# A change to a kernel

A Trainium2 kernel in raw Bass. Each change is traced through the code before it is run; then its result is given, and at the end why.

## The inputs

From the reference program:

~~~python
D_MODEL = 1024
BATCH = 1
SEQ = 512
DEPTH = 2
GRID_W = 64
CTX_LEN = 256
HEAD_DIM = 64
N_GROUPS = 4
GROUP_WIDTH = D_MODEL // N_GROUPS
MIX_WIDTH = N_GROUPS * GROUP_WIDTH
N_HEADS = GROUP_WIDTH // HEAD_DIM
N_KV_HEADS = N_HEADS // 2
KV_WIDTH = N_KV_HEADS * HEAD_DIM
WIN = 128
BLOCK = 128
NA_ROWS = 8
NA_COLS = 16
HGRN_CHUNK = 64
D_FF = 256 * ((8 * D_MODEL // 3 + 255) // 256)
CONV_W = 3
ROPE_BASE = 10000.0
ALPHA = (2 * DEPTH) ** 0.25
BETA = (8 * DEPTH) ** -0.25
EPS = 1e-6
IN_SPLIT = (GROUP_WIDTH, KV_WIDTH, KV_WIDTH,
            GROUP_WIDTH, KV_WIDTH, KV_WIDTH,
            GROUP_WIDTH, GROUP_WIDTH, GROUP_WIDTH, GROUP_WIDTH, GROUP_WIDTH,
            GROUP_WIDTH, GROUP_WIDTH, GROUP_WIDTH)
IN_WIDTH = sum(IN_SPLIT)
kernel_name = 'hybrid_parallel_groups_dit_block'
_drawn_inputs = setup_inputs
def setup_inputs(seed: int = 0) -> dict:
    key = jax.random.key(seed)
    ks = jax.random.split(key, 19)
    f32 = jnp.float32
    nrm = lambda k, shape, s: jax.random.normal(k, shape, f32) * s
    return {
        'x': nrm(ks[0], (BATCH, SEQ, D_MODEL), 1.0),
        'c': nrm(ks[1], (BATCH, D_MODEL), 1.0),
        'ctx': nrm(ks[2], (BATCH, CTX_LEN, D_MODEL), 1.0),
        'c_ctx': nrm(ks[3], (D_MODEL,), 1.0),
        'w_mod': nrm(ks[4], (DEPTH, D_MODEL, 6 * D_MODEL), 0.5 * D_MODEL ** -0.5),
        'b_mod': nrm(ks[5], (DEPTH, 6 * D_MODEL), 0.02),
        'w_in': nrm(ks[6], (DEPTH, D_MODEL, IN_WIDTH), D_MODEL ** -0.5),
        'w_out': nrm(ks[7], (DEPTH, MIX_WIDTH, D_MODEL), BETA * MIX_WIDTH ** -0.5),
        'ln_g': 1.0 + nrm(ks[8], (DEPTH, 2, D_MODEL), 0.02),
        'ln_b': nrm(ks[9], (DEPTH, 2, D_MODEL), 0.02),
        'attn_sink': nrm(ks[10], (DEPTH, N_HEADS), 1.0),
        'qk_norm': 1.0 + nrm(ks[11], (DEPTH, 2, HEAD_DIM), 0.02),
        'hgrn_lb_logits': nrm(ks[12], (2, DEPTH, GROUP_WIDTH), 1.0),
        'hgrn_onorm': 1.0 + nrm(ks[13], (DEPTH, GROUP_WIDTH), 0.02),
        'na_rpb': nrm(ks[14], (DEPTH, N_HEADS, 2 * NA_ROWS - 1, 2 * NA_COLS - 1), 0.1),
        'ffn_w_up': nrm(ks[15], (DEPTH, D_MODEL, 2 * D_FF), D_MODEL ** -0.5),
        'ffn_conv_w': nrm(ks[16], (DEPTH, CONV_W, 2 * D_FF), CONV_W ** -0.5),
        'ffn_conv_b': nrm(ks[17], (DEPTH, 2 * D_FF), 0.02),
        'ffn_w_down': nrm(ks[18], (DEPTH, D_FF, D_MODEL), BETA * D_FF ** -0.5),
    }
def setup_inputs(seed=0):
    import zlib
    import numpy as np
    out = dict(_drawn_inputs(seed))
    spreads = {}
    factors = {'ctx': 6.257,
     'c_ctx': 2.754,
     'b_mod': 5.721,
     'attn_sink': 64.0,
     'qk_norm': 8.0,
     'hgrn_lb_logits': 8.0,
     'hgrn_onorm': 47.695,
     'na_rpb': 64.0,
     'ffn_conv_b': 8.0}
    for name, (base, spread) in spreads.items():
        noise = np.random.default_rng([zlib.crc32(name.encode()), seed]).standard_normal(out[name].shape)
        drawn = base * np.exp(spread * noise) if base else spread * noise
        out[name] = jnp.asarray(drawn.astype(out[name].dtype))
    for name, factor in factors.items():
        out[name] = (out[name] * factor).astype(out[name].dtype)
    return out
~~~

## The kernel

This version passes the check below. Parts that the changes do not touch are left out, as marked.

~~~python
import concourse.bass as bass
from concourse import mybir
from contextlib import ExitStack
import math
D_MODEL, SEQ, CTX, DEPTH = 1024, 512, 256, 2
P = 128
KT = D_MODEL // P
TOK = SEQ + CTX
NLT, NCT = SEQ // P, CTX // P
NT = NLT + NCT
HEADS, HD = 4, 64
D_FF = 256 * ((8 * D_MODEL // 3 + 255) // 256)
FT = D_FF // P
# ... lines 14 to 16 left out
NEG = -1e30
LEVELS = 7
GRID_W, NA_ROWS, NA_COLS = 64, 8, 16
BIAS_ROWS = 2 * NA_ROWS - 2
SLOT = 2048
RING = 3
ACT_LEVELS = 2
KDN = 4
DN_GROUPS = -(-FT // KDN)
QA, KVA, QB, KVB, QC, IC, FCF, FCB, GC, QD, KD, VD = range(12)
FEATURE = (QC, FCF, FCB, QD, KD)
LATENT_ONLY = (QA, QB, QC, GC, QD)
MOD_FIRST = 8
def slot_parts(l, s):
    ctx = l + 1 < DEPTH or s not in LATENT_ONLY
# ... lines 32 to 55 stand in the diff
    m = units + 1 - first
# ... lines 57 to 69 stand in the diff
            u.append(("up", l, j, 0))
            for _ in range(mods_behind(j)):
# ... lines 72 to 77 left out
STREAM = list(dict.fromkeys(USES))
# ... lines 79 to 88 stand in the diff
        holder[place] = n
# ... lines 90 to 103 stand in the diff
    with stack:
        H = sb("H", NT * D_MODEL)
        X = sb("X", KT * TOK)
        U = sb("U", 21504)
        W = sb("W", 9984)
        WR = sb("WR", RING * SLOT)
# ... lines 110 to 116 left out
        XH = nc.alloc_sbuf_tensor_at("XH", [P, KT * TOK], f32r, offset=starts["X"])
        XL = nc.alloc_sbuf_tensor_at("XL", [P, KT * TOK], f32r, offset=starts["U"] + 4 * FT * TOK)
        EU = nc.alloc_sbuf_tensor_at("EU", [P, 21504], f32r, offset=starts["U"])
# ... lines 120 to 125 stand in the diff
        x3 = X[:, :].rearrange("p (k t) -> p k t", k=KT)
        xh3 = XH[:, :].rearrange("p (k t) -> p k t", k=KT)
        xl3 = XL[:, :].rearrange("p (k t) -> p k t", k=KT)
        whole = lambda e: (e[:, 0:2 * TOK], e[:, 2 * TOK:ENTRY])
# ... lines 130 to 162 left out
        pick = SC[:, 99:101]
# ... lines 164 to 170 stand in the diff
        rss = ST[:, 220:236]
# ... lines 172 to 192 left out
        lnp_of = lambda m: W[:, 1536:3584] if m % 2 else U[:, FT * TOK - 2048:FT * TOK]
# ... lines 194 to 202 left out
        nsink = ST[:, 236:244].rearrange("p (l h) -> p l h", l=DEPTH)
# ... lines 204 to 210 stand in the diff
        e_lb = sem("e_lb")
        halves = sem("halves")
        bias_in = sem("bias_in")
        ln_in = sem("ln_in")
# ... lines 215 to 223 left out
        tp_lat = sem("tp_lat")
# ... lines 225 to 230 stand in the diff
        xc_low = sem("xc_low")
        h_scaled = sem("h_scaled")
        h_ready = sem("h_ready")
        folded = sem("folded")
        x_lat = sem("x_lat")
        x_ctx = sem("x_ctx")
# ... lines 237 to 241 left out
        acts_low = sem("acts_low")
        rows_low = sem("rows_low")
        tile_used = sem("tile_used")
        job_sum = sem("job_sum")
        job_act = sem("job_act")
        roped = sem("roped")
        rot_tp = sem("rot_tp")
# ... lines 249 to 286 left out
        acc_sum = sem("acc_sum")
# ... lines 288 to 291 left out
        ln_done = sem("ln_done")
# ... lines 293 to 305 left out
        jobs = []
# ... lines 307 to 329 left out
        jobs_of = [[j for j in jobs if j.l == l] for l in range(DEPTH)]
        own_of = [[j for j in js if j.at is None] for js in jobs_of]
# ... lines 332 to 369 left out
        beside = {}
# ... lines 371 to 442 left out
        for key in STREAM:
# ... lines 444 to 468 left out
        ctx_before = [KT * sum(s[2] for s in stages[:m]) for m in range(5)]
        res = [(l, i) for l in range(DEPTH) for i in range(2)]
        tiles_before = [sum(tiles(l) for l, _ in res[:m]) for m in range(5)]
        def ga_before(m):
            return sum(4 if has_ctx(l) else 2 for l, _ in res[:m])
        def rope_end(l):
            return sum(j.rope for j in jobs if j.l <= l)
# ... lines 476 to 489 left out
        k_tiles = [[] for _ in res]
        n_q = n_used = 0
        for m, (l, i) in enumerate(res):
            total = FT if i else KT
            for n in range(2):
                single = KT - 4 if i == 0 else (FT - 2, FT - 6)[n]
                for k in range(total):
# ... lines 497 to 504 left out
                    q.key = ("down" if i else "out", l, n, k // KDN)
                    q.entry = entries[i][q.i % len(entries[i])]
# ... lines 507 to 517 stand in the diff
        def wait_all(eng, *pairs):
# ... lines 519 to 523 left out
        def unit_end(l):
            us = [u for u in units if u.l <= l]
            return len(us), sum(u.out for u in us), sum(u.state for u in us)
# ... lines 527 to 533 stand in the diff
            return bank(2 + n % 4)
        def lat_bank(m, k):
            return bank((0, 1, 6, 7)[k % 4] if m == 0 else (4 if m % 2 else 6) + k % 2)
        def ctx_bank(m, k):
            return bank((6, 6, 4)[m] + k % 2, 256)
        restored = [tiles(0), NLT, NLT]
        def restored_by(m):
            return sum(restored[:m])
# ... lines 542 to 547 left out
        def _(sp):
            for dst, src in ((PR[:, 0:1312], params), (CN[:, :], consts), (W[:, 0:2 * LEVELS * 64], masks)):
# ... lines 550 to 571 stand in the diff
                    rows = slice(32 * (k % 4), 32 * (k % 4) + 32)
                    mm = pe.matmul(mod_bank(n)[rows, 0:256], cond[:, k, :], wk[:, k, :],
# ... lines 574 to 587 left out
                mm.then_inc(mod_sum, 1)
# ... lines 589 to 595 stand in the diff
                    pe.wait_ge(xd_raw if k % 2 else x_raw, (k - 4) // 2 + 1)
                for t in range(NLT):
                    if m > 0 and k == 0:
                        pe.wait_ge(ln_done, tiles_before[m - 1] + t + 1)
# ... lines 600 to 606 stand in the diff
                    pe.wait_ge(freed, count + k - 1)
                if m > 0 and k == 0:
                    pe.wait_ge(ln_done, tiles_before[m])
                for t in range(NCT):
                    mm = pe.transpose(ctx_bank(m, k)[:, t * P:(t + 1) * P], h3[:, NLT + t, k * P:(k + 1) * P], ident)
                mm.then_inc(tp_ctx, 1)
# ... lines 613 to 622 left out
            def turn_all(m):
                for k in range(KT + 1):
                    if k < KT:
# ... lines 626 to 631 stand in the diff
                        n = MOD_FIRST + j.mac - 1
# ... lines 633 to 661 stand in the diff
                        pe.wait_ge(roped, q.r + 1)
# ... lines 663 to 913 left out
        def _(act):
# ... lines 915 to 923 left out
            def copy_mod(n):
# ... lines 925 to 927 left out
# ... lines 928 to 946 stand in the diff
                            act.wait_ge(x_val, KT * l + k + 1)
                            act.activation(xh3[:, k, 0:SEQ], xv[:, k % 2, :], ACT.Copy).then_inc(x_high, 1)
                        if with_ctx and k >= 1:
                            act.wait_ge(xc_val, k)
                            act.activation(xh3[:, k - 1, SEQ:TOK], xvc[:, (k - 1) % 2, :], ACT.Copy).then_inc(xc_high, 1)
            def take_projections(l, js):
# ... lines 953 to 959 stand in the diff
                        act.wait_ge(job_sum, j.sum)
                        ps3 = bank(j.bank).rearrange("p (i c) -> p i c", i=2)
                        if j.kind == "feat":
                            lo, hi = (0, SEQ) if j.b == 0 else (SEQ, TOK)
# ... lines 964 to 966 left out
                        elif j.rope:
# ... lines 968 to 970 left out
                            if j.r >= 3:
                                act.wait_ge(roped, j.r - 2)
                            ins = act.activation(raw[:, j.r % 3, :], bank(j.bank), ACT.Copy)
                        else:
# ... lines 975 to 980 stand in the diff
                        tb = bank(7)
                        cols = slice(q.a * 256, q.a * 256 + 256)
# ... lines 983 to 987 left out
            def hgrn(l):
                us = units_of[l]
                act.preload_act_table_set("natural_log_exp_and_others")
                for i in range(-3, len(us)):
# ... lines 992 to 995 left out
                    if 0 <= i + 2 < len(us):
# ... lines 997 to 1006 left out
                        if u.out:
# ... lines 1008 to 1015 left out
                            act.activation(E[:, 1:8, :], E[:, 1:8, :], ACT.Exp, scale=-1.0)
# ... lines 1017 to 1028 stand in the diff
                    for c in chunks_at[l, i]:
                        if c.eng != "act":
                            continue
                        act.wait_ge(p_tp, c.index + 1)
# ... lines 1033 to 1062 left out
            def gates(m):
                l, i = res[m]
                def take_gates(v):
                    for hf in range(2):
                        act.wait_ge(ga_sum, ga_before(m) + 2 * v + hf + 1)
                        act.activation(gav[:, v, hf * 512:(hf + 1) * 512], bank(2 + hf), ACT.Copy).then_inc(ga_in, 1)
                if i == 0:
                    wait_all(act, (o_norm, quads_end(l)), (pt_act, copies_end(l)[0]))
                    act.dma_start(lnp_of(m), ln_rows[m].partition_broadcast(P)).then_inc(ln_in, 16)
                else:
                    act.wait_ge(up_sum, 2 * FT * (l + 1))
                for q in k_tiles[m]:
# ... lines 1075 to 1080 stand in the diff
                        take_gates(1)
                    if q.k % KDN == 0:
                        act.wait_ge(w_arrived[PLAN[SLOT_AT[q.key]][0]], 16 * PLAN[SLOT_AT[q.key]][1])
# ... lines 1084 to 1094 left out
                for t in range(tiles(l)):
                    b = bnb[:, t, :]
                    if m < 3:
                        act.wait_ge(rstd_ready, tiles_before[m] + t + 1)
                        step(act.activation(b[:, 15:16], b[:, 12:13], ACT.Copy, scale=b[:, 14:15]))
# ... lines 1100 to 1105 stand in the diff
                    jg = FT * l + j
# ... lines 1107 to 1109 left out
                    act.activation(sl[jg % 2][:, 0:n], at[jg % 2][:, 0:n], ACT.Silu).then_inc(gate_ready, 1)
# ... lines 1111 to 1139 left out
        def _(dve):
# ... lines 1141 to 1170 left out
            step(dve.memset(sel[64:P, 1:2], 1.0))
# ... lines 1172 to 1178 stand in the diff
                for k in range(KT):
# ... lines 1180 to 1191 left out
            def mod_out(l, i, src):
# ... lines 1193 to 1195 left out
                if 4 <= i < 8 or 16 <= i < 20:
                    step(dve.tensor_tensor(o, s3, b, ALU.add))
                    dve.tensor_scalar(o, o, 1.0, None, ALU.add).then_inc(mod_done, 1)
                else:
# ... lines 1200 to 1209 stand in the diff
                shift = lambda k, v: mod3[:, l, j0 + k, v:v + 1]
                if m == 0:
                    dve.wait_ge(mod_done, MOD_FIRST)
# ... lines 1213 to 1227 stand in the diff
                        dve.wait_ge(tp_lat, KT * m + k + 1)
# ... lines 1229 to 1542 left out
            def residual(m):
# ... lines 1544 to 1559 left out
                for n in range(2):
                    low_parts(k_tiles[m][:ahead] if n == 0 else k_tiles[m][ahead:])
                    for t in range(nt):
                        job = n * nt + t
# ... lines 1564 to 1570 stand in the diff
                                fold_norm(m)
                            else:
                                dve.wait_ge(ln_in, 16 * (m + 1))
                        dve.wait_ge(acc_sum, 2 * tb + job + 1)
# ... lines 1575 to 1631 left out
        def _(pool):
# ... lines 1633 to 1639 left out
            def head_roots(js):
                for j in js:
                    if j.rope and j.slot in (QB, KVB):
# ... lines 1643 to 1647 left out
                        ins.then_inc(root_ready, 1)
# ... lines 1649 to 1657 stand in the diff
                        u = us[i + 3]
                        f = cz[u.d][:, u.b, u.t * P:(u.t + 1) * P]
                        y = YB[u.g % 2]
                        pool.wait_ge(e_in, 8 * l + 4 * u.d + (2 if u.t < NLT else 0) + u.b + 1)
# ... lines 1662 to 1669 left out
                    if 0 <= i + 1 < len(us):
# ... lines 1671 to 1682 left out
                        if u.out:
# ... lines 1684 to 1690 stand in the diff
                step(pool.tensor_scalar(ross[:, 0:n], ross[:, 0:n], 1.0 / HD, EPS, ALU.mult, ALU.add))
# ... lines 1692 to 1697 stand in the diff
# ... lines 1698 to 1712 left out
            def low_part(u):
                pool.wait_ge(w_high, u.c + 1)
# ... lines 1715 to 1729 stand in the diff
# ... lines 1730 to 1739 left out
                for j in range(FT):
# ... lines 1741 to 1746 left out
                    if j < restored[2 * l]:
                        restore(2 * l, j)
# ... lines 1749 to 1754 stand in the diff
# ... lines 1755 to 1773 left out
        late = (np.arange(P) % (2 * h)) >= h
# ... lines 1775 to 1777 left out
def kernel(x, c, ctx, c_ctx, w_mod, b_mod, w_in, w_out, ln_g, ln_b, attn_sink, qk_norm, hgrn_lb_logits,
# ... lines 1779 to 1782 left out
    A = np.asarray
# ... lines 1784 to 1787 left out
    weights = np.zeros((len(STREAM), P, SLOT), f)
    for n, (kind, l, i, g) in enumerate(STREAM):
        if kind == "up":
            w = w_up[l].reshape(KT, P, 2, FT, P)[:, :, :, i, :].transpose(1, 0, 2, 3)
        elif kind in ("mod", "in"):
# ... lines 1793 to 1806 left out
    params = np.concatenate([q.reshape(P, -1) for q in (
        cv, per(A(b_mod)), per(conv), lbl, every(A(qk_norm)), every(A(hgrn_onorm)), every(A(attn_sink)),
        np.stack([per(A(ln_g).reshape(2 * DEPTH, D_MODEL)), per(A(ln_b).reshape(2 * DEPTH, D_MODEL))], 2))], 1)
    rpb = A(na_rpb)
    bias = np.full((DEPTH, 2, GRID_W, HEADS, BIAS_ROWS, GRID_W), NEG, f)
# ... lines 1812 to 1816 left out
    bias = bias.reshape(DEPTH, P, HEADS, BIAS_ROWS * GRID_W)
    ln_rows = np.concatenate([A(ln_g), A(ln_b)], -1).reshape(2 * DEPTH, 2 * D_MODEL)
# ... lines 1819 to 1822 left out
# ... lines 1823 to 1828 stand in the diff
~~~

## The check

Each version is built for the chip and then run in the instruction-level simulator with its race detector on. The run must end, and the outputs must be finite and agree with the reference within bounds. A version can fail by a data race, a semaphore race, a deadlock, NaN or inf, wrong values, a read of memory that it has not written, or a refusal by the build. The simulator fills memory that was never written with NaN and refuses most reads of bytes that still belong to an earlier tile.

## Change 1, to the kernel above

~~~diff
--- before.py
+++ after.py
@@ -32,24 +32,21 @@
     if s in (FCF, FCB):
         return [("feat", b, w) for w in (1, 0) for b in range(2)]
     if s in FEATURE:
-        return [("feat", b, w) for b in range(2) for w in range(1 + ctx)]
+        return [("feat", b, w) for w in range(1 + ctx) for b in range(2)]
     return [("tok", p, 0) for p in range(2 + ctx)]
+ORDER = (QC, GC, IC, FCF, FCB, QA, KVA, QB, KVB, VD, QD, KD)
+PIECES = 4
 def mixer_jobs(l):
     whole = lambda s: [(("in", l, s, 0), p) for p in slot_parts(l, s)]
     gate = whole(FCF)
     own = whole(QC) + whole(GC) + whole(IC)
     extra = [(("mod", 0, i, 0), ("mod", i, 0)) for i in range(MOD_FIRST, 24)] if l == 0 else []
-    mixed, n = [], len(own)
-    for k, part in enumerate(own):
+    mixed, n = own[:1], len(own) - 1
+    for k, part in enumerate(own[1:]):
         mixed += [part] + extra[k * len(extra) // n:(k + 1) * len(extra) // n]
     mixed += gate[:2]
     back = whole(FCB)
-    turned = [p for s in (QA, KVA, QB, KVB) for p in whole(s)]
-    plain = [p for s in (QD, KD, VD) for p in whole(s)]
-    rest = turned[:3]
-    for k in range(len(turned) - 3):
-        rest += [plain[k], turned[k + 3]]
-    rest += plain[len(turned) - 3:]
+    rest = [p for s in ORDER[5:] for p in whole(s)]
     beside = {-2: gate[2:3], -1: gate[3:4], 0: back[:2], 1: back[2:3], 2: back[3:4]}
     units = 4 * NT
     first = 3
@@ -57,13 +54,36 @@
     for i in range(m):
         beside[first + i] = rest[i * len(rest) // m:(i + 1) * len(rest) // m]
     return mixed, beside
+def weight_splits(l):
+    own, beside = mixer_jobs(l)
+    first = {}
+    for i in sorted(beside):
+        for key, _ in beside[i]:
+            first.setdefault(ORDER.index(key[2]), i)
+    behind, late = {}, {}
+    starts = [n for n, (key, _) in enumerate(own) if key[0] == "in"]
+    for at in range(4):
+        opening = [n for n in starts if own[n][0][2] == ORDER[at]][0] + (at == 0)
+        behind[opening] = at + 1
+    for at in range(5, len(ORDER)):
+        begin = first[at - 1]
+        for q in range(PIECES):
+            late.setdefault(begin + (1, 2, 2, 3)[q], []).append((at, q))
+    return behind, late
 def mods_behind(j):
     return 0 if j == 0 else 2 if j < 4 else 1
 def uses():
     u = [("mod", 0, i, 0) for i in range(MOD_FIRST)]
     for l in range(DEPTH):
         own, beside = mixer_jobs(l)
-        u += [key for key, _ in own] + [key for i in sorted(beside) for key, _ in beside[i]]
+        behind, late = weight_splits(l)
+        for n, (key, _) in enumerate(own):
+            u.append(key)
+            if n in behind:
+                u.append(("in", l, ORDER[behind[n]], 0))
+        for i in range(-2, 4 * NT + 1):
+            u += [("in", l, ORDER[at], 0) for at, _ in late.get(i, [])]
+            u += [key for key, _ in beside[i]]
         u += [("out", l, n, g) for n in range(2) for g in range(KT // KDN)]
         nxt = list(range(24)) if l + 1 < DEPTH else []
         for j in range(FT):
@@ -79,10 +99,12 @@
 SLOT_AT = {key: n for n, key in enumerate(STREAM)}
 def ring_plan():
     final = {key: n for n, key in enumerate(USES)}
-    holder, count, plan = [None] * RING, [0] * RING, []
+    places = RING + 1
+    holder, count, plan = [None] * places, [0] * places, []
     for n, key in enumerate(STREAM):
         kind, l = key[:2]
-        free = range(1 if kind in ("up", "down") or (kind == "mod" and l > 0) else 0, RING)
+        inner = kind in ("up", "down") or l > 0 and (kind == "mod" or key == ("in", l, QC, 0))
+        free = range(1 if inner else 0, places if kind == "mod" and l == 0 else RING)
         place = min(free, key=lambda p: -1 if holder[p] is None else final[STREAM[holder[p]]])
         count[place] += 1
         plan.append((place, count[place], holder[place]))
@@ -90,14 +112,14 @@
     return plan
 PLAN = ring_plan()
 ENTRY = 2 * TOK + 2 * 512
-def hybrid_backbone(nc, weights, x, ctx_in, consts, masks, params, bias_d, ln_rows, out):
+def hybrid_backbone(nc, weights, x, ctx_in, consts, masks, params, bias_d, ln_rows, kept, out):
     f32, u8 = mybir.dt.float32, mybir.dt.uint8
     f32r = mybir.dt.float32r
     ALU, ACT, AX = mybir.AluOpType, mybir.ActivationFunctionType, mybir.AxisListType.X
     stack = ExitStack()
     starts = {}
     def sb(name, cols, dt=f32):
-        starts[name] = nc.sbuf_base
+        starts[name] = -(-nc.sbuf_base // 32) * 32
         return stack.enter_context(nc.sbuf_tensor(name, [P, cols], dt))
     def sem(name):
         return stack.enter_context(nc.semaphore(name))
@@ -120,6 +142,8 @@
         EV = nc.alloc_sbuf_tensor_at("EV", [P, 2 * TOK], f32r, offset=starts["W"] + 4 * 1536)
         EW = nc.alloc_sbuf_tensor_at("EW", [P, 2 * ENTRY], f32r, offset=starts["W"] + 4 * 6656)
         WS = nc.alloc_sbuf_tensor_at("WS", [P, 2 * SLOT], f32r, offset=starts["W"] + 4 * 7680)
+        HL = nc.alloc_sbuf_tensor_at("HL", [P, NT * D_MODEL], f32r, offset=starts["H"])
+        WL = nc.alloc_sbuf_tensor_at("WL", [P, RING * SLOT], f32r, offset=starts["WR"])
         def bank(n, cols=512):
             return PS[n // 2][:, (n % 2) * 512:(n % 2) * 512 + cols]
         h3 = H[:, :].rearrange("p (t d) -> p t d", t=NT)
@@ -164,7 +188,28 @@
         zcol = SC[:, 101:102]
         mhalf = SC[:, 64:64 + 32]
         mod3 = MOD[:, :].rearrange("p (l j v) -> p l j v", l=DEPTH, j=48)
-        ring = WR[:, :].rearrange("p (r c) -> p r c", r=RING)
+        xlat = HL[:, 0:KT * SEQ].rearrange("p (k t) -> p k t", k=KT)
+        xctx = HL[:, KT * SEQ:].rearrange("p (k t) -> p k t", k=KT)
+        vlat = U[:, 7680:7680 + KT * SEQ].rearrange("p (k t) -> p k t", k=KT)
+        vctx = U[:, 11776:11776 + KT * CTX].rearrange("p (k t) -> p k t", k=KT)
+        lnp_mixer = x3[:, :, SEQ:TOK]
+        places = [WR[:, r * SLOT:(r + 1) * SLOT] for r in range(RING)] + [U[:, 17920:17920 + SLOT]]
+        pair = lambda e, at: e[:, at:at + 512].rearrange("p (c n) -> p c n", c=2)
+        def high_piece(l, at, q):
+            if l > 0 and at == 0:
+                return pair(EU, 3072 + 512 * q)
+            if ORDER[at] == QD:
+                return pair(EU, 17408 + 512 * q)
+            if ORDER[at] == KD:
+                if q == 3:
+                    return EU[:, 10496:10496 + 2 * 3840].rearrange("p (c n) -> p c n", c=2)[:, :, 0:256]
+                return pair(EU, (19456, 9984, 13824)[q])
+            if at % 2:
+                return pair(EU, 15360 + 512 * q)
+            return pair(EU, (19968, 20480, 20992, 17408)[q])
+        def raw_piece(t, l, at, q):
+            place = PLAN[SLOT_AT["in", l, ORDER[at], 0]][0]
+            return pair(t, place * SLOT + 512 * q)
         raw = U[:, 18432:19968].rearrange("p (r c) -> p r c", r=3)
         rot = [U[:, 9984:10496], U[:, 13824:14336]]
         rb = [U[:, 10496:10752], U[:, 14336:14592]]
@@ -204,7 +249,7 @@
         at = [W[:, 1536 + i * 768:1536 + (i + 1) * 768] for i in range(2)]
         vt = [W[:, 3072 + i * 768:3072 + (i + 1) * 768] for i in range(2)]
         sl = [W[:, 4608 + i * 768:4608 + (i + 1) * 768] for i in range(2)]
-        w_arrived = [sem(f"w_arrived{r}") for r in range(RING)]
+        w_arrived = [sem(f"w_arrived{r}") for r in range(RING + 1)]
         consts_in = sem("consts_in")
         h_in = sem("h_in")
         sc_ready = sem("sc_ready")
@@ -225,6 +270,13 @@
         tp_ctx = sem("tp_ctx")
         x_raw = sem("x_raw")
         xd_raw = sem("xd_raw")
+        p_val = sem("p_val")
+        pc_val = sem("pc_val")
+        xl_pool = sem("xl_pool")
+        xl_dve = sem("xl_dve")
+        in_high = sem("in_high")
+        in_low = sem("in_low")
+        h_kept = sem("h_kept")
         x_val = sem("x_val")
         xc_val = sem("xc_val")
         xc_high = sem("xc_high")
@@ -507,11 +559,21 @@
                     q.before = k_tiles[m][q.i - len(entries[i])].done if q.i >= len(entries[i]) else None
                     release[q.key] = (rows_low, q.q + 1)
                     k_tiles[m].append(q)
+        splits = [weight_splits(l) for l in range(DEPTH)]
+        first_job, last_sum = {}, {}
+        for j in jobs:
+            if j.kind != "mod":
+                j.order = ORDER.index(j.slot)
+                first_job.setdefault((j.l, j.order), j)
+                last_sum[j.l, j.order] = j.sum
+        def pieces_to(l, at, q):
+            return PIECES * (len(ORDER) * l + at) + q + 1
+        POOL_K = 3
         def split_parts(q, nt):
             a, r = q.entry
             return (a[:, 0:nt * P], a[:, TOK:TOK + nt * P]), (r[:, 0:512], r[:, 512:])
         def rows_of(q):
-            return ring[:, PLAN[SLOT_AT[q.key]][0], (q.k % KDN) * 512:(q.k % KDN) * 512 + 512]
+            return places[PLAN[SLOT_AT[q.key]][0]][:, (q.k % KDN) * 512:(q.k % KDN) * 512 + 512]
         def before_up(l):
             n = max(n for n in range(SLOT_AT["up", l, 0, 0]) if PLAN[n][0] == 0)
             return release[STREAM[n]]
@@ -527,7 +589,7 @@
         def mods_done(l):
             return 24 * (l + 1)
         def half_slot(u):
-            return ring[:, PLAN[SLOT_AT[u.key]][0], :].rearrange("p (k h c) -> p k h c", k=KT, h=2)[:, :, u.half, :]
+            return places[PLAN[SLOT_AT[u.key]][0]].rearrange("p (k h c) -> p k h c", k=KT, h=2)[:, :, u.half, :]
         def maps_of(u, hh):
             return bank(2 + 2 * (u.g % 2) + hh)[:, 0:LEVELS * 64]
         def mod_bank(n):
@@ -550,22 +612,22 @@
                 sp.dma_start(dst, src).then_inc(consts_in, 16)
             sp.dma_start(h3[:, 0:NLT, :], x.rearrange("(t p) d -> p t d", p=P)).then_inc(h_in, 16)
             for n, key in enumerate(STREAM):
-                if n == 4:
-                    sp.dma_start(h3[:, NLT:NT, :], ctx_in.rearrange("(t p) d -> p t d", p=P)).then_inc(h_in, 16)
                 place, count, before = PLAN[n]
                 if before is not None:
                     sp.wait_ge(*release[STREAM[before]])
+                if n == 4:
+                    sp.dma_start(h3[:, NLT:NT, :], ctx_in.rearrange("(t p) d -> p t d", p=P)).then_inc(h_in, 16)
                 if place == 0 and key[1] > 0 and STREAM[before][1] < key[1]:
                     sp.wait_ge(acc_sum, 2 * tiles_before[2 * key[1]])
                 half = key[0] == "down" and key[3] == DN_GROUPS - 1 and FT % KDN
                 cols = (FT % KDN) * 512 if half else SLOT
-                sp.dma_start(ring[:, place, 0:cols], weights[n, :, 0:cols]).then_inc(w_arrived[place], 16)
+                sp.dma_start(places[place][:, 0:cols], weights[n, :, 0:cols]).then_inc(w_arrived[place], 16)
         @block.tensor
         def _(pe):
             def slot(key):
                 place, count, _ = PLAN[SLOT_AT[key]]
                 pe.wait_ge(w_arrived[place], 16 * count)
-                return ring[:, place, :]
+                return places[place]
             def mod_products(n, key):
                 wk = slot(key).rearrange("p (k c) -> p k c", k=KT)
                 for k in range(KT):
@@ -589,7 +651,7 @@
             pe.wait_ge(consts_in, 48)
             pe.wait_ge(cond_ready, 1)
             def turn_latent(m, k):
-                freed, count = (None, (x_val, 0), (x_lat, KT), (x_val, KT))[m] or (None, 0)
+                freed, count = (None, (x_val, 0), (p_val, KT), (x_val, KT))[m] or (None, 0)
                 if m > 0 and k >= 2:
                     pe.wait_ge(freed, count + k - 1)
                 if m == 0 and k >= 4:
@@ -600,7 +662,7 @@
                     mm = pe.transpose(lat_bank(m, k)[:, t * P:(t + 1) * P], h3[:, t, k * P:(k + 1) * P], ident)
                 mm.then_inc(tp_lat, 1)
             def turn_context(m, k):
-                freed, count = ((x_ctx, 0), (xc_val, 0), (x_ctx, KT))[m]
+                freed, count = ((pc_val, 0), (xc_val, 0), (pc_val, KT))[m]
                 if m == 0 and k == 0:
                     pe.wait_ge(h_in, 32)
                 if k >= 2:
@@ -626,6 +688,45 @@
                         turn_latent(m, k)
                     if k >= 1:
                         turn_context(m, k - 1)
+            def job_product(j, i, k, wl, xl, start, stop):
+                half = k % 2
+                w = (raw_piece(WL, j.l, j.order, k // 2) if wl else high_piece(j.l, j.order, k // 2))[:, half, :]
+                if j.kind == "feat":
+                    lat = (xlat[:, k, :] if xl else xh3[:, k, 0:SEQ])
+                    con = (xctx[:, k, :] if xl else xh3[:, k, SEQ:TOK])
+                    acts = con if j.b else lat
+                    return pe.matmul(bank(j.bank, CTX if j.b else SEQ), w[:, j.a * P:(j.a + 1) * P], acts, start=start, stop=stop)
+                t = 2 * j.a + i
+                if xl:
+                    acts = xlat[:, k, t * P:(t + 1) * P] if t < NLT else xctx[:, k, (t - NLT) * P:(t - NLT + 1) * P]
+                else:
+                    acts = xh3[:, k, t * P:(t + 1) * P]
+                return pe.matmul(bank(j.bank)[:, i * 256:(i + 1) * 256], acts, w, start=start, stop=stop)
+            def opening(l, js):
+                for j in js:
+                    for k in range(KT):
+                        if j is js[0]:
+                            pe.wait_ge(x_lat, KT * l + k + 1)
+                            if k % 2 == 0:
+                                pe.wait_ge(in_high, pieces_to(l, 0, k // 2))
+                        job_product(j, 0, k, False, False, start=(k == 0), stop=False)
+                for j in js:
+                    for k in range(KT):
+                        if j is js[0] and k % 2 == 0:
+                            pe.wait_ge(in_low, pieces_to(l, 0, k // 2))
+                        job_product(j, 0, k, True, False, start=False, stop=False)
+                for j in js:
+                    for k in range(KT):
+                        if j is js[0]:
+                            if k < POOL_K:
+                                pe.wait_ge(xl_pool, 2 * POOL_K * l + k + 1)
+                            else:
+                                pe.wait_ge(xl_dve, 2 * (KT - POOL_K) * l + k - POOL_K + 1)
+                        mm = job_product(j, 0, k, False, True, start=False, stop=(k == KT - 1))
+                    mm.then_inc(job_sum, 1)
+                if l == 0:
+                    for k in range(KT):
+                        turn_context(0, k)
             def projections(l, js):
                 for j in js:
                     if j.kind == "mod":
@@ -633,29 +734,22 @@
                         pe.wait_ge(mod_done, n - 3)
                         mod_products(n, j.key)
                         continue
-                    wk = slot(j.key).rearrange("p (k c) -> p k c", k=KT)
+                    if j is jobs_of[l][0]:
+                        opening(l, js[:2])
+                        continue
+                    if j is jobs_of[l][1]:
+                        continue
                     if j.freed:
                         pe.wait_ge(job_act, j.freed)
-                    opening = j is jobs_of[l][0]
-                    if not opening:
-                        pe.wait_ge(x_ctx, KT * (l + 1))
-                    if j.kind == "feat":
-                        lo, hi = (0, SEQ) if j.b == 0 else (SEQ, TOK)
+                    pe.wait_ge(in_low, pieces_to(l, j.order, PIECES - 1))
+                    pe.wait_ge(x_ctx, KT * (l + 1))
+                    pe.wait_ge(xl_pool, 2 * POOL_K * (l + 1))
+                    pe.wait_ge(xl_dve, 2 * (KT - POOL_K) * (l + 1))
+                    for i in range(2 if j.kind == "tok" else 1):
                         for k in range(KT):
-                            if opening:
-                                pe.wait_ge(x_lat, KT * l + k + 1)
-                            mm = pe.matmul(bank(j.bank)[:, 0:hi - lo], wk[:, k, j.a * P:(j.a + 1) * P],
-                                           x3[:, k, lo:hi], start=(k == 0), stop=(k == KT - 1))
-                    else:
-                        for i in range(2):
-                            t = 2 * j.a + i
-                            for k in range(KT):
-                                mm = pe.matmul(bank(j.bank)[:, i * 256:(i + 1) * 256], x3[:, k, t * P:(t + 1) * P],
-                                               wk[:, k, :], start=(k == 0), stop=(k == KT - 1))
+                            for n, (wl, xl) in enumerate(((False, False), (True, False), (False, True))):
+                                mm = job_product(j, i, k, wl, xl, start=(k == 0 and n == 0), stop=(k == KT - 1 and n == 2))
                     mm.then_inc(job_sum, 1)
-                    if opening and l == 0:
-                        for k in range(KT):
-                            turn_context(0, k)
                     for n in j.mods:
                         mod_columns(n)
                     for q in j.turns:
@@ -928,19 +1022,37 @@
                 act.activation(modrow[:, n % 4, :], mod_bank(n)[:, 0:256], ACT.Copy).then_inc(mod_copied, 1)
             for k in range(0, KT, 2):
                 act.wait_ge(tp_lat, k + 1)
-                act.activation(x3[:, k, 0:SEQ], lat_bank(0, k), ACT.Copy).then_inc(x_raw, 1)
+                act.activation(vlat[:, k, :], lat_bank(0, k), ACT.Copy).then_inc(x_raw, 1)
             for i in range(MOD_FIRST):
                 copy_mod(i)
+            def high_weights(l, at, q):
+                place, count, _ = PLAN[SLOT_AT["in", l, ORDER[at], 0]]
+                if q == 0:
+                    act.wait_ge(w_arrived[place], 16 * count)
+                    if at >= 2:
+                        act.wait_ge(job_sum, last_sum[l, at - 2])
+                    elif l > 0 and at == 1:
+                        act.wait_ge(acc_sum, 2 * tiles_before[2 * l])
+                    if ORDER[at] in (QD, KD):
+                        act.wait_ge(roped, rope_end(l))
+                        act.wait_ge(rot_tp, rope_end(l))
+                act.activation(high_piece(l, at, q), raw_piece(WR, l, at, q), ACT.Copy).then_inc(in_high, 1)
+            def high_context(l, k):
+                act.wait_ge(pc_val, KT * l + k + 1)
+                act.activation(xh3[:, k, SEQ:TOK], vctx[:, k, :], ACT.Copy).then_inc(x_ctx, 1)
             def modulate(m):
                 l, j0, with_ctx = stages[m]
-                if m == 0:
-                    return
-                elif m == 2:
-                    act.wait_ge(folded, m)
-                    for k in range(KT):
-                        act.wait_ge(tp_lat, KT * m + k + 1)
-                        act.activation(x3[:, k, 0:SEQ], lat_bank(m, k), ACT.Identity, bias=mod3[:, l, j0 + k, 0:1],
-                                       scale=mod3[:, l, j0 + 8 + k, 0:1]).then_inc(x_lat, 1)
+                if m % 2 == 0:
+                    if l > 0:
+                        act.wait_ge(acts_low, k_tiles[m - 1][-1].q + 1)
+                    for k in range(KT + 1):
+                        if k < KT:
+                            if k % 2 == 0:
+                                high_weights(l, 0, k // 2)
+                            act.wait_ge(p_val, KT * l + k + 1)
+                            act.activation(xh3[:, k, 0:SEQ], vlat[:, k, :], ACT.Copy).then_inc(x_lat, 1)
+                        if l > 0 and k >= 1:
+                            high_context(l, k - 1)
                 else:
                     for k in range(KT + 1):
                         if k < KT:
@@ -953,7 +1065,7 @@
                 dest = {QC: lambda a: cq[:, a, :], FCF: lambda a: cz[0][:, a, :], FCB: lambda a: cz[1][:, a, :],
                         QD: lambda a: qT["D"][:, a, :], KD: lambda a: kT["D"][:, a, :]}
                 tok_dest = {IC: ci, GC: cg, VD: vv["D"]}
-                for j in js:
+                for n_j, j in enumerate(js):
                     if j.kind == "mod":
                         copy_mod(MOD_FIRST + j.mac - 1)
                     else:
@@ -975,6 +1087,13 @@
                             ins = act.activation(tok_dest[j.slot][:, 2 * j.a:2 * j.a + 2, :], ps3,
                                                  ACT.Silu if j.slot == GC else ACT.Copy)
                         ins.then_inc(job_act, 1)
+                    if js is own_of[l]:
+                        if l == 0 and n_j == 1:
+                            for k in range(KT):
+                                high_context(l, k)
+                        if n_j in splits[l][0]:
+                            for q in range(PIECES):
+                                high_weights(l, splits[l][0][n_j], q)
                     for q in j.turns:
                         act.wait_ge(rot_tp, q.r + 1)
                         grp = "A" if q.slot in (QA, KVA) else "B"
@@ -1017,12 +1136,21 @@
                         act.activation(DEC[:, u.g % 4:u.g % 4 + 1], cb[:, last:last + 1], ACT.Exp)
                         act.activation(E[:, 8, :], cb, ACT.Exp, bias=cb[:, last:last + 1], scale=-1.0).then_inc(expd, 1)
                     take_projections(l, beside.get((l, i - 1), []))
+                    for at, q in splits[l][1].get(i, []):
+                        high_weights(l, at, q)
                 for i in (len(us) - 1, len(us)):
                     take_projections(l, beside[l, i])
                 act.wait_ge(o_out, unit_end(l)[1])
                 act.wait_ge(s_new, unit_end(l)[2])
                 act.wait_ge(atd, unit_end(l)[1])
                 act.dma_start(biasv, bias_d[l]).then_inc(bias_in, 16)
+                if l == 0:
+                    act.dma_start(h3[:, 0:NLT, :], x.rearrange("(t p) d -> p t d", p=P)).then_inc(h_in, 16)
+                    act.dma_start(h3[:, NLT:NT, :], ctx_in.rearrange("(t p) d -> p t d", p=P)).then_inc(h_in, 16)
+                else:
+                    act.wait_ge(h_kept, 16 * NLT)
+                    act.dma_start(h3[:, 0:NLT, :], kept.rearrange("(t p) d -> p t d", p=P)).then_inc(h_in, 16)
+                    act.dma_start(lnp_mixer, ln_rows[2 * l - 1].rearrange("(k c) -> k c", k=KT).partition_broadcast(P)).then_inc(ln_in, 16)
             def attention(l):
                 au = atts_of[l]
                 for i in range(len(au) + 2):
@@ -1075,6 +1203,7 @@
                     if q.i == 2:
                         if i == 1:
                             act.wait_ge(hid_ready, FT * (l + 1))
+                        if m == 3:
                             act.dma_start(lnp_of(m), ln_rows[m].partition_broadcast(P)).then_inc(ln_in, 16)
                         take_gates(0)
                     if q.i == 4 and has_ctx(l):
@@ -1100,6 +1229,9 @@
                         step(act.activation(b[:, 15:16], b[:, 15:16], ACT.Copy, scale=-1.0))
                         act.activation(h3[:, t, :], h3[:, t, :], ACT.Identity, bias=b[:, 15:16],
                                        scale=b[:, 14:15]).then_inc(ln_done, 1)
+                        if m == 1 and t < NLT:
+                            act.wait_ge(ln_done, tiles_before[m] + t + 1)
+                            act.dma_start(kept[t * P:(t + 1) * P, :], h3[:, t, :]).then_inc(h_kept, 16)
             def ffn(l):
                 n = TOK if has_ctx(l) else SEQ
                 def gate(j):
@@ -1172,7 +1304,7 @@
             dve.memset(mhalf, -0.5).then_inc(halves, 1)
             def mod_macs(key, mac):
                 place, count, _ = PLAN[SLOT_AT[key]]
-                wk = ring[:, place, :].rearrange("p (k c) -> p k c", k=KT)
+                wk = places[place].rearrange("p (k c) -> p k c", k=KT)
                 if mac >= 3:
                     dve.wait_ge(mod_sum, MOD_FIRST + mac - 2)
                 dve.wait_ge(w_arrived[place], 16 * count)
@@ -1200,10 +1332,24 @@
                     dve.tensor_tensor(o, s3, b, ALU.add).then_inc(mod_done, 1)
             for k in range(1, KT, 2):
                 dve.wait_ge(tp_lat, k + 1)
-                dve.tensor_copy(x3[:, k, 0:SEQ], lat_bank(0, k)).then_inc(xd_raw, 1)
+                dve.tensor_copy(vlat[:, k, :], lat_bank(0, k)).then_inc(xd_raw, 1)
             for i in range(MOD_FIRST):
                 dve.wait_ge(mod_sum, i + 1)
                 mod_out(0, i, mod_bank(i)[:, 256:260])
+            def low_acts(l, con):
+                if con:
+                    dve.wait_ge(tp_ctx, ctx_before[2 * l] + KT)
+                else:
+                    dve.wait_ge(tp_lat, KT * (2 * l + 1))
+                    if l > 0:
+                        dve.wait_ge(h_kept, 16 * NLT)
+                for k in range(POOL_K, KT):
+                    dve.wait_ge(x_ctx if con else x_lat, KT * l + k + 1)
+                    if con:
+                        ins = dve.tensor_tensor(xctx[:, k, :], vctx[:, k, :], xh3[:, k, SEQ:TOK], ALU.subtract)
+                    else:
+                        ins = dve.tensor_tensor(xlat[:, k, :], vlat[:, k, :], xh3[:, k, 0:SEQ], ALU.subtract)
+                    ins.then_inc(xl_dve, 1)
             def modulate(m):
                 l, j0, with_ctx = stages[m]
                 scale = lambda k, v: mod3[:, l, j0 + 8 + k, v:v + 1]
@@ -1213,15 +1359,24 @@
                     dve.wait_ge(x_raw, KT // 2)
                     dve.wait_ge(xd_raw, KT // 2)
                     for k in range(KT):
-                        t = x3[:, k, 0:SEQ]
-                        dve.tensor_scalar(t, t, scale(k, 0), shift(k, 0), ALU.mult, ALU.add).then_inc(x_lat, 1)
+                        t = vlat[:, k, :]
+                        dve.tensor_scalar(t, t, scale(k, 0), shift(k, 0), ALU.mult, ALU.add).then_inc(p_val, 1)
+                    low_acts(l, 0)
                 else:
                     dve.wait_ge(folded, m)
                 if m % 2 == 0:
-                    for k in range(KT):
-                        dve.wait_ge(tp_ctx, ctx_before[m] + k + 1)
-                        dve.tensor_scalar(x3[:, k, SEQ:TOK], ctx_bank(m, k), scale(k, 1), shift(k, 1), ALU.mult,
-                                          ALU.add).then_inc(x_ctx, 1)
+                    for k in range(KT + 1):
+                        if m > 0 and k < KT:
+                            dve.wait_ge(tp_lat, KT * m + k + 1)
+                            dve.tensor_scalar(vlat[:, k, :], lat_bank(m, k), scale(k, 0), shift(k, 0), ALU.mult,
+                                              ALU.add).then_inc(p_val, 1)
+                        if k >= 1:
+                            dve.wait_ge(tp_ctx, ctx_before[m] + k)
+                            dve.tensor_scalar(vctx[:, k - 1, :], ctx_bank(m, k - 1), scale(k - 1, 1), shift(k - 1, 1), ALU.mult,
+                                              ALU.add).then_inc(pc_val, 1)
+                    if m > 0:
+                        low_acts(l, 0)
+                    low_acts(l, 1)
                     return
                 for k in range(KT + 1):
                     if k < KT:
@@ -1564,7 +1719,7 @@
                         if job == 0:
                             dve.wait_ge(ga_in, ga_before(m + 1))
                             if m == 0:
-                                dve.wait_ge(h_in, 32)
+                                dve.wait_ge(h_in, 64)
                             else:
                                 dve.wait_ge(h_ready, restored_by(m))
                             if m < 3:
@@ -1649,9 +1804,13 @@
                         roots[0] += 1
             def hgrn(l):
                 us = units_of[l]
-                if l > 0:
-                    for t in range(restored[2 * l - 1]):
-                        restore(2 * l - 1, t)
+                for q in range(PIECES):
+                    low_weights(l, 0, q)
+                low_acts(l, 0)
+                low_acts(l, 1)
+                for n in sorted(splits[l][0]):
+                    for q in range(PIECES):
+                        low_weights(l, splits[l][0][n], q)
                 pool.wait_ge(mod_done, mods_done(l))
                 for i in range(-3, len(us)):
                     if 0 <= i + 3 < len(us):
@@ -1684,7 +1843,10 @@
                             pool.tensor_tensor(QK[u.g % 4], cq[:, u.b, u.t * P:(u.t + 1) * P], KB[u.g % 4], ALU.mult)
                         pool.tensor_tensor(KE[u.g % 2][:, lo:8, :], EX[u.g % 2][:, 1 + lo:9, :],
                                            KB[u.g % 4].unsqueeze(1).broadcast_to([P, 8 - lo, P]), ALU.mult).then_inc(ke, 1)
+                    for at, q in splits[l][1].get(i - 1, []):
+                        low_weights(l, at, q)
                     head_roots(beside.get((l, i - 1), []))
+                assert max(splits[l][1]) < len(us) - 1
                 head_roots(beside[l, len(us) - 1])
                 n = 2 * tiles(l) * 2
                 pool.wait_ge(ro_sq, 2 * (l + 1))
@@ -1692,6 +1854,24 @@
                 for c in range(0, n, n // 4):
                     ins = pool.tensor_tensor(ross[:, c:c + n // 4], ross[:, c:c + n // 4], mhalf[:, 0:n // 4], ALU.pow)
                 ins.then_inc(ro_rstd, 1)
+            def low_weights(l, at, q):
+                pool.wait_ge(in_high, pieces_to(l, at, q))
+                pool.tensor_tensor(raw_piece(WL, l, at, q), raw_piece(WR, l, at, q), high_piece(l, at, q),
+                                   ALU.subtract).then_inc(in_low, 1)
+            def low_acts(l, con):
+                if con:
+                    pool.wait_ge(tp_ctx, ctx_before[2 * l] + KT)
+                else:
+                    pool.wait_ge(tp_lat, KT * (2 * l + 1))
+                    if l > 0:
+                        pool.wait_ge(h_kept, 16 * NLT)
+                for k in range(POOL_K):
+                    pool.wait_ge(x_ctx if con else x_lat, KT * l + k + 1)
+                    if con:
+                        ins = pool.tensor_tensor(xctx[:, k, :], vctx[:, k, :], xh3[:, k, SEQ:TOK], ALU.subtract)
+                    else:
+                        ins = pool.tensor_tensor(xlat[:, k, :], vlat[:, k, :], xh3[:, k, 0:SEQ], ALU.subtract)
+                    ins.then_inc(xl_pool, 1)
             def scale_bias(l):
                 pool.wait_ge(bias_in, 16 * (l + 1))
                 pool.tensor_scalar(U[:, 0:HEADS * BIAS_ROWS * 64], U[:, 0:HEADS * BIAS_ROWS * 64], 1.0 / SCALE, None,
@@ -1715,15 +1895,23 @@
                 pool.tensor_tensor(ws5[:, u.c % 2, 1], half_slot(u), ws5[:, u.c % 2, 0],
                                    ALU.subtract).then_inc(w_low, 1)
             def restore(m, t):
-                lnp = lnp_of(m)
                 if t == 0:
                     pool.wait_ge(ln_in, 16 * (m + 1))
-                    pool.wait_ge(tp_lat, KT * (m + 2))
-                    if m < 2:
-                        pool.wait_ge(tp_ctx, ctx_before[m + 2])
-                pool.tensor_tensor(h3[:, t, :], h3[:, t, :], lnp[:, 0:1024], ALU.mult).then_inc(h_scaled, 1)
+                    if m == 1:
+                        pool.wait_ge(h_in, 80)
+                    else:
+                        pool.wait_ge(tp_lat, KT * (m + 2))
+                        if m < 2:
+                            pool.wait_ge(tp_ctx, ctx_before[m + 2])
+                if m == 1:
+                    row = h3[:, t, :].rearrange("p (k c) -> p k c", c=CTX)
+                    gain, offset = lnp_mixer[:, 0:4, :], lnp_mixer[:, 4:8, :]
+                else:
+                    row = h3[:, t, :]
+                    gain, offset = lnp_of(m)[:, 0:1024], lnp_of(m)[:, 1024:2048]
+                pool.tensor_tensor(row, row, gain, ALU.mult).then_inc(h_scaled, 1)
                 pool.wait_ge(h_scaled, restored_by(m) + t + 1)
-                pool.tensor_tensor(h3[:, t, :], h3[:, t, :], lnp[:, 1024:2048], ALU.add).then_inc(h_ready, 1)
+                pool.tensor_tensor(row, row, offset, ALU.add).then_inc(h_ready, 1)
             def gated(l):
                 n = TOK if has_ctx(l) else SEQ
                 m = 2 * l + 1
@@ -1749,6 +1937,9 @@
             for l in range(DEPTH):
                 hgrn(l)
                 scale_bias(l)
+                if l > 0:
+                    for t in range(restored[2 * l - 1]):
+                        restore(2 * l - 1, t)
                 layer_norm(2 * l)
                 gated(l)
                 layer_norm(2 * l + 1)
@@ -1823,6 +2014,7 @@
     aps = [nc.dram_tensor(f"in_{k}", v.shape, mybir.dt.from_np(v.dtype), kind="ExternalInput").ap()
            for k, v in arrays.items()]
     out = nc.dram_tensor("out_h", (SEQ, D_MODEL), mybir.dt.float32, kind="ExternalOutput").ap()
-    hybrid_backbone(nc, *aps, out)
+    kept = nc.dram_tensor("kept", (SEQ, D_MODEL), mybir.dt.float32, kind="Internal").ap()
+    hybrid_backbone(nc, *aps, kept, out)
     r = run_bass_kernel_spmd(nc, [{f"in_{k}": v for k, v in arrays.items()}], core_ids=[0])
     return r.results[0]["out_h"].reshape(1, SEQ, D_MODEL)
~~~

### Trace

1. Hunks, in order.
- Part lists: feature parts reordered; new `ORDER`, `PIECES = 4`; `rest` is now plain `ORDER[5:]`.
- `weight_splits`: places the four split pieces of each `ORDER` slot after QC behind own jobs or at unit indices `late`. `uses` follows it.
- `ring_plan`: fourth place for layer-0 mods, in U 17920:19968. New `kept` argument; `starts` rounded to 32.
- `HL`, `WL`: f32r views of H and WR; `xlat`, `xctx`, `vlat`, `vctx`, `lnp_mixer`, `high_piece`, `raw_piece`.
- Semaphores `p_val`, `pc_val`, `xl_pool`, `xl_dve`, `in_high`, `in_low`, `h_kept`.
- SP: the `n == 4` context load moves behind its release wait. PE: `job_product`, `opening`, three products per k.
- ACT: `high_weights`, `high_context`, reloads of h3 after `hgrn`, `ln_in` load moved, `kept` stores. DVE and Pool: `low_acts`, `low_weights`, `restore` changes.

2. The SP move. With four places, layer-0 mods n = 0..3 have no holder, and n = 4 waits for the first release. With three places, that release was waited at n = 3, just before the context load. The load therefore still follows the first release, so the `h_in` 16/32 sequence is as it was.

3. H reused as `xlat`. `xlat` covers columns 0:4096, which are tiles 0 to 3; `xctx` covers 4096:6144, tiles 4 and 5. Could a low part overwrite a tile before its transpose? Both `low_acts` wait `tp_lat` at `KT * (2 * l + 1)` or `tp_ctx` at `ctx_before[2 * l] + KT`, and at l = 1 also `h_kept` at 64, the full count of four stores. That closes it. DVE covers k = 3..7 and Pool k = 0..2; the PE thresholds `2 * (KT - POOL_K) * l` and `2 * POOL_K * l` match 10 and 6 increments per layer.

4. High pieces against `raw` and `rot`. QD uses 17408:19456 and KD uses 19456:19968 plus the rot and rb ranges. `high_weights` waits `roped` and `rot_tp` at `rope_end(l)` for both, and `last_sum[l, at - 2]` for the earlier weights. These overlaps close on the printed lines.

5. Counting of `in_high`. PE waits `in_low >= pieces_to(l, j.order, 3)`, and Pool's `low_weights` waits `in_high >= pieces_to(l, at, q)`. ACT must therefore issue the pieces before it blocks on a job that needs them. The ACT loop in `hgrn`, at trip i, reads:
`take_projections(l, beside.get((l, i - 1), []))`
`for at, q in splits[l][1].get(i, []): high_weights(l, at, q)`
Trip i therefore first waits `job_sum` for the jobs of beside[i-1], and only afterwards issues the pieces late[i]. A slot whose first job sits at beside[b] needs all its pieces at i <= b. Does `begin + (1, 2, 2, 3)[q]`, with begin = first[at - 1], guarantee that? Only if the preceding slot's jobs span at least three trips.

6. Layer 0 by hand. `units = 24`, `first = 3`, `m = 22`. The rest lengths are QA 3, KVA 3, QB 3, KVB 3, VD 3, QD 4, KD 4, total 23. `i * 23 // 22` gives one job per trip and two on the last.
- QA stands at 3,4,5; KVA at 6,7,8; QB at 9; and so on; QD at 18..21; KD from 22.
- at = 5 (QA): first[4] = 0 for FCB, pieces at 1,2,2,3; the job is at 3.
- at = 6 (KVA): first[5] = 3, pieces at 4,5,5,6; the job is at 6.
- at = 11 (KD): first[10] = 18, pieces at 19,20,20,21; the job is at 22.
Each last piece is issued by ACT one trip before the job is waited for. Layer 0 runs through.

7. Layer 1 by hand. `ctx = l + 1 < DEPTH or s not in LATENT_ONLY` is false for QA, QB and QD. Lengths are QA 2, KVA 3, QB 2, KVB 3, VD 3, QD 2, KD 4, total 19 over the same 22 trips. The element r lands at the i where (i+1)*19//22 first exceeds r:
- r = 0: i = 0 gives 19//22 = 0, empty; i = 1 gives 38//22 = 1. QA's first job is at beside[4].
- r = 1: i = 2 (57//22 = 2), beside[5].
- r = 2, KVA's first: i = 3 (76//22 = 3), beside[6].
- r = 3, 4: beside[7], beside[8].
So first[5] = 4 and first[6] = 6, and at = 6 gets pieces at 5,6,6,7. KVA's last piece has i = 7, while its first job sits at beside[6].

8. Following that to the end. ACT at trip 7 of `hgrn(1)` calls `take_projections` for beside[6], the first KVA job, whose body does `act.wait_ge(job_sum, j.sum)`. PE must finish that job first, and it waits `in_low >= pieces_to(1, 6, 3)` = 4*(12+6)+3+1 = 76. Pool can raise `in_low` to 76 only after `in_high >= 76`. The 76th `in_high` is `high_weights(1, 6, 3)`, which ACT issues in late[7], behind the blocked wait. Could another increment supply it? Only `high_weights` increments `in_high`, one per piece in this order, so the count stands at 75. The engine runs its own stream in order, so the later copy cannot pass the wait. The cycle is ACT -> PE -> Pool -> ACT.

9. Is the unit index perhaps shifted in an unseen line? `beside[l, len(us) - 1]` and `beside[l, len(us)]` match keys 23 and 24 = 3 + 21, so `beside` in the body uses the same indices. Pool's `splits[l][1].get(i - 1, [])` uses those indices too. The assert `max(splits[l][1]) < len(us) - 1` checks only the tail: layer 1's maximum is 22 < 23.

10. A second place of the same kind: QD in layer 1 is r = 13 and 14, at beside[19] and [20]; KD is r = 15, at beside[21]. Its pieces are at 20,21,21,22, again one trip late. QB (first job 9, last piece 9) and KVB (first job 12, last piece 12) are fine.

11. `ln_in`. At the end of `hgrn(1)` ACT starts the m = 1 row load, and Pool's `restore(1, 0)` waits 32. ACT's m = 2 load in `gates(2)` waits only `o_norm` and `pt_act`; no printed line puts it after Pool's wait or after the first load's completion. Both loads could then feed the wait for 32, since the Trainium skill's DMA page warns about two DMAs in flight sharing one semaphore. The attention lines are left out, so this is only possible, and it comes after trip 7 of `hgrn(1)`.

12. Weighing. The stall of step 8 holds on every schedule and is met in layer 1's mixer before anything of step 11. Layer 0 gives no earlier fault on the printed lines. The forecast is a deadlock among ACT, PE and Pool at KVA's fourth weight piece in layer 1.

Verdict before the run: it deadlocks (chance of passing: 4 in 100).

### Result

The version deadlocked.

~~~text
DeadlockException: Deadlock detected!
simulate(): machine quiescent with 10 timeline(s) still parked — deadlock:
  Core 0: PE waits for PL, PL waits for PE.
  Core 0: PE is stuck at I-9173 (EventSemaphore, just before kernel.py:704): in_low (Sem129) is 75 and must be >= 76. PL I-22729 (TensorTensor, kernel.py:1859) would add 1, but comes 3 instructions after I-22725, where PL is stuck; 20 more instructions would add to it.
  Core 0: PL is stuck at I-22725 (EventSemaphore, just before kernel.py:1843): maps (Sem162) is 27 and must be >= 28. PE I-9247 (Matmult, kernel.py:783) would add 1, but comes 70 instructions after I-9173, where PE is stuck; 12 more instructions would add to it.
  Core 0: ACT is stuck at I-15516 (Activation, kernel.py:1082): job_sum (Sem148) is 58 and must be >= 59. PE I-9222 (Matmult, kernel.py:704) would add 1, but comes 49 instructions after I-9173, where PE is stuck; 16 more instructions would add to it.
  Core 0: SP is stuck at I-277 (DMACopy, kernel.py:624): job_sum (Sem148) is 58 and must be >= 61. PE I-9222 (Matmult, kernel.py:704) would add 1, but comes 49 instructions after I-9173, where PE is stuck; 16 more instructions would add to it.
~~~

## Trying a fix

Steps 7 and 8 found it: `in_low` 75 of 76 is KVA's fourth piece and `job_sum` 59 its first job; PL parks earlier, at `maps` 28. Cap every piece at `first[at]`, which also mends KD (step 10). Step 11's `ln_in` overlap needs the first load awaited.

~~~diff
--- before.py
+++ after.py
@@ -69,5 +69,5 @@
         begin = first[at - 1]
         for q in range(PIECES):
-            late.setdefault(begin + (1, 2, 2, 3)[q], []).append((at, q))
+            late.setdefault(min(begin + (1, 2, 2, 3)[q], first[at]), []).append((at, q))
     return behind, late
 def mods_behind(j):
@@ -1197,4 +1197,6 @@
                 if i == 0:
                     wait_all(act, (o_norm, quads_end(l)), (pt_act, copies_end(l)[0]))
+                    if m > 0:
+                        act.wait_ge(ln_in, 16 * m)
                     act.dma_start(lnp_of(m), ln_rows[m].partition_broadcast(P)).then_inc(ln_in, 16)
                 else:
~~~

KVA's pieces move to 5, 6, 6, 6 and KD's to 20, 21, 21, 21. Pool already reached KVA's third piece at index 6, so the fourth can follow it before the `maps` wait. Piece order, `STREAM` and the slot plan stay the same. The `ln_in` wait for 32 counts loads already issued. What the deadlock may still hide is the rest of layer 1, above all the reuse of H and X and code left out. Chance of passing: 66 in 100.

The patched version passed the check.

The run confirms the cap: layer 1 finishes, in the simulator and not on a chip. It cures the fault: KVA's and KD's fourth pieces move one trip earlier, so three pieces share trip 6 and three share trip 21. The `ln_in` guard was in the same patch and no run tested it alone, so neither its need nor the race of step 11 is proven.

## Why change 1 failed

The deciding rule comes from the code: a slot's last piece may not stand at a later index than its first job. Fixed offsets keep it only where the preceding slot's first job lies at least three trips earlier. Before the change PE's jobs read the loaded slot directly, so no ACT or Pool piece stood between load and job. A chip would hang too: the Trainium skill's page on debugging hangs names unsatisfiable semaphore waits as a cause.

The trace in hindsight. The forecast of a deadlock was right, and step 7 decided it: "KVA's last piece has i = 7, while its first job sits at beside[6]".

Step 8's cycle through ACT follows from the code, but the reported pair is PE and Pool. Pool stopped earlier, at `maps`, a wait in left-out lines.

Step 6 is false in "Each last piece is issued by ACT one trip before the job is waited for". KD's last piece is at trip 21, and its job at `beside[22]` is waited for at trip 23, two trips later.

Step 11 rested partly on left-out attention lines, and the failing run stopped before layer 1's attention. In the patched version `act.wait_ge(ln_in, 16 * m)` precedes the m = 2 load, so its increments come after those that Pool's wait for 32 counts.

To carry over. When weight preparation is scheduled by offsets from the previous slot's first job, compute the last piece's index and the consumer's index for every layer, above all where a slot has fewer jobs. Then check the trip at which each producing engine actually reaches that piece.
